# Cross-attention heads reworked into pairs, with the probability transpose moved from TensorE to a VectorE block transpose and a DRAM round trip

A Trainium2 kernel in raw Bass, reviewed for correctness before it was run.

## The reference

~~~python
import jax, jax.numpy as jnp
from jax import lax
import numpy as np
import math
D_MODEL = 2048
BATCH = 1
SEQ = 256
DEPTH = 1
PLE_DIM = 256
CHUNK = 128
SGU_GROUPS = 8
SGU_GROUP_DIM = 128
SGU_WIDTH = SGU_GROUPS * SGU_GROUP_DIM
SB_HEADS = 8
SB_HEAD_DIM = 128
SB_WIDTH = SB_HEADS * SB_HEAD_DIM
Q_BLOCK = 128
FFN_HIDDEN = ((8 * D_MODEL + 3 * 256 - 1) // (3 * 256)) * 256
EPS = 1e-6
IN_COLS = 2 * SGU_WIDTH + 3 * SB_WIDTH + 2 * D_MODEL
def rmsnorm(x, g):
    xf = x.astype(jnp.float32)
    y = xf * lax.rsqrt(jnp.mean(xf * xf, axis=-1, keepdims=True) + EPS)
    return (y * g.astype(jnp.float32)).astype(x.dtype)
def chunked_spatial_gating(u, v, w_s, b_s):
    B, S, G, C = v.shape
    tri = jnp.tril(jnp.ones((CHUNK, CHUNK), dtype=w_s.dtype))
    ws = w_s * tri[None]
    vc = v.reshape(B, S // CHUNK, CHUNK, G, C)
    mixed = jnp.einsum('gts,bnsgc->bntgc', ws, vc)
    mixed = mixed + jnp.transpose(b_s)[None, None, :, :, None]
    return u * mixed.reshape(B, S, G, C)
def stick_breaking_attention(q, k, v):
    B, S, H, Dh = q.shape
    nb = S // Q_BLOCK
    scale = Dh ** -0.5
    qf = jnp.transpose(q, (0, 2, 1, 3))
    kf = jnp.transpose(k, (0, 2, 1, 3))
    vf = jnp.transpose(v, (0, 2, 1, 3))
    key_pos = jnp.arange(S, dtype=jnp.int32)
    def one_block(blk):
        start = blk * Q_BLOCK
        qi = lax.dynamic_slice_in_dim(qf, start, Q_BLOCK, axis=2)
        z = jnp.einsum('bhqd,bhkd->bhqk', qi, kf).astype(jnp.float32) * scale
        q_pos = start + jnp.arange(Q_BLOCK, dtype=jnp.int32)
        strict = key_pos[None, :] < q_pos[:, None]
        log_beta = jax.nn.log_sigmoid(z)
        log_1m = jnp.where(strict, jax.nn.log_sigmoid(-z), jnp.zeros_like(z))
        tail = lax.cumsum(log_1m, axis=3, reverse=True) - log_1m
        w = jnp.where(strict, jnp.exp(log_beta + tail), jnp.zeros_like(z))
        return jnp.einsum('bhqk,bhkd->bhqd', w.astype(vf.dtype), vf)
    out = lax.map(one_block, jnp.arange(nb, dtype=jnp.int32))
    out = jnp.transpose(out, (1, 0, 3, 2, 4))
    return out.reshape(B, S, H, Dh)
def first_inputs(seed: int = 0) -> dict:
    key = jax.random.key(seed)
    ks = jax.random.split(key, 20)
    f = jnp.float32
    def nrm(k, shape, fan_in):
        return jax.random.normal(k, shape, f) * (fan_in ** -0.5)
    def gain(k, shape):
        return 1.0 + 0.05 * jax.random.normal(k, shape, f)
    return {
        "x": jax.random.normal(ks[0], (BATCH, SEQ, D_MODEL), f),
        "p": jax.random.normal(ks[1], (DEPTH, BATCH, SEQ, PLE_DIM), f),
        "attn_norm_g": gain(ks[2], (DEPTH, D_MODEL)),
        "w_in": nrm(ks[3], (DEPTH, D_MODEL, IN_COLS), D_MODEL),
        "sgu_norm_g": gain(ks[4], (DEPTH, SGU_GROUPS, SGU_GROUP_DIM)),
        "w_s": nrm(ks[5], (DEPTH, SGU_GROUPS, CHUNK, CHUNK), CHUNK),
        "b_s": 1.0 + 0.1 * jax.random.normal(ks[6], (DEPTH, SGU_GROUPS, CHUNK), f),
        "q_norm_g": gain(ks[7], (DEPTH, SB_HEAD_DIM)),
        "k_norm_g": gain(ks[8], (DEPTH, SB_HEAD_DIM)),
        "w_up_a": nrm(ks[9], (DEPTH, SGU_WIDTH, D_MODEL), SGU_WIDTH),
        "w_up_b": nrm(ks[10], (DEPTH, SB_WIDTH, D_MODEL), SB_WIDTH),
        "w_o": nrm(ks[11], (DEPTH, D_MODEL, D_MODEL), D_MODEL),
        "ffn_norm_g": gain(ks[12], (DEPTH, D_MODEL)),
        "w_ffn_in": nrm(ks[13], (DEPTH, D_MODEL, 2 * FFN_HIDDEN), D_MODEL),
        "w_ffn_out": nrm(ks[14], (DEPTH, FFN_HIDDEN, D_MODEL), FFN_HIDDEN),
        "ple_norm_g": gain(ks[15], (DEPTH, D_MODEL)),
        "w_ple_gate": nrm(ks[16], (DEPTH, D_MODEL, D_MODEL), D_MODEL),
        "w_ple": nrm(ks[17], (DEPTH, PLE_DIM, D_MODEL), PLE_DIM),
    }
def first_block(x, p, attn_norm_g, w_in, sgu_norm_g, w_s, b_s, q_norm_g, k_norm_g,
              w_up_a, w_up_b, w_o, ffn_norm_g, w_ffn_in, w_ffn_out,
              ple_norm_g, w_ple_gate, w_ple):
    B, S, D = x.shape
    c0 = SGU_WIDTH
    c1 = c0 + SGU_WIDTH
    c2 = c1 + SB_WIDTH
    c3 = c2 + SB_WIDTH
    c4 = c3 + SB_WIDTH
    c5 = c4 + D_MODEL
    for i in range(DEPTH):
        h = rmsnorm(x, attn_norm_g[i])
        proj = h @ w_in[i]
        u = proj[..., :c0]
        v_sgu = proj[..., c0:c1]
        q = proj[..., c1:c2]
        k = proj[..., c2:c3]
        v_att = proj[..., c3:c4]
        g_a = proj[..., c4:c5]
        g_b = proj[..., c5:]
        u = jax.nn.gelu(u).reshape(B, S, SGU_GROUPS, SGU_GROUP_DIM)
        v_sgu = rmsnorm(jax.nn.gelu(v_sgu).reshape(B, S, SGU_GROUPS, SGU_GROUP_DIM), sgu_norm_g[i])
        y_a = chunked_spatial_gating(u, v_sgu, w_s[i], b_s[i]).reshape(B, S, SGU_WIDTH)
        q = rmsnorm(q.reshape(B, S, SB_HEADS, SB_HEAD_DIM), q_norm_g[i])
        k = rmsnorm(k.reshape(B, S, SB_HEADS, SB_HEAD_DIM), k_norm_g[i])
        v_att = v_att.reshape(B, S, SB_HEADS, SB_HEAD_DIM)
        y_b = stick_breaking_attention(q, k, v_att).reshape(B, S, SB_WIDTH)
        merged = jax.nn.sigmoid(g_a) * (y_a @ w_up_a[i]) + jax.nn.sigmoid(g_b) * (y_b @ w_up_b[i])
        x = x + merged @ w_o[i]
        h = rmsnorm(x, ffn_norm_g[i])
        hid = h @ w_ffn_in[i]
        gate = hid[..., :FFN_HIDDEN]
        up = hid[..., FFN_HIDDEN:]
        x = x + (jax.nn.silu(gate) * up) @ w_ffn_out[i]
        ple = p[i] @ w_ple[i]
        x = x + jax.nn.sigmoid(rmsnorm(x, ple_norm_g[i]) @ w_ple_gate[i]) * ple
    return x
N_MEM = 256
D_MIX = D_MODEL
D_CONV = 3 * D_MIX // 8
D_POOL = 3 * D_MIX // 8
D_XATT = D_MIX // 4
CONV_HEAD_DIM = 128
CONV_HEADS = D_CONV // CONV_HEAD_DIM
CONV_WIDTH = 3
POOL_WINDOWS = (2, 4, 8, 16)
POOL_GROUPS = len(POOL_WINDOWS)
POOL_GROUP_DIM = D_POOL // POOL_GROUPS
XATT_HEADS = 4
XATT_HEAD_DIM = D_XATT // XATT_HEADS
D_FF = ((8 * D_MODEL // 3 + 255) // 256) * 256
FFN_CONV_WIDTH = 3
D_IN = 3 * D_CONV + D_POOL + D_XATT
def rmsnorm_2(x, g):
    xf = x.astype(jnp.float32)
    y = xf * lax.rsqrt(jnp.mean(xf * xf, axis=-1, keepdims=True) + EPS)
    return (y * g.astype(jnp.float32)).astype(x.dtype)
def causal_dwconv(u, w):
    k = w.shape[0]
    s = u.shape[1]
    up = jnp.pad(u, ((0, 0), (k - 1, 0), (0, 0)))
    out = w[k - 1] * u
    for j in range(k - 1):
        out = out + w[j] * up[:, j:j + s]
    return out
def causal_pool_minus_self(v):
    s = v.shape[1]
    vf = v.astype(jnp.float32)
    c = jnp.pad(jnp.cumsum(vf, axis=1), ((0, 0), (1, 0), (0, 0), (0, 0)))
    t = jnp.arange(s, dtype=jnp.float32)[None, :, None]
    outs = []
    for g, k in enumerate(POOL_WINDOWS):
        cg = c[:, :, g]
        hi = cg[:, 1:]
        lo = jnp.pad(cg[:, :s + 1 - k], ((0, 0), (k - 1, 0), (0, 0)))
        cnt = jnp.minimum(t + 1.0, float(k))
        outs.append((hi - lo) / cnt - vf[:, :, g])
    return jnp.stack(outs, axis=2).astype(v.dtype)
def second_inputs(seed: int = 0) -> dict:
    key = jax.random.key(seed)
    ks = jax.random.split(key, 18)
    f32 = jnp.float32
    nrm = lambda k, shape, scale: (jax.random.normal(k, shape, f32) * scale)
    gain = lambda k, shape: 1.0 + 0.05 * jax.random.normal(k, shape, f32)
    L = DEPTH
    return {
        "x": jax.random.normal(ks[0], (BATCH, SEQ, D_MODEL), f32),
        "mem": jax.random.normal(ks[1], (BATCH, N_MEM, D_MODEL), f32),
        "g_mix": gain(ks[2], (L, D_MODEL)),
        "g_mem": gain(ks[3], (L, D_MODEL)),
        "w_in": nrm(ks[4], (L, D_MODEL, D_IN), D_MODEL ** -0.5),
        "conv_w": nrm(ks[5], (L, CONV_WIDTH, D_CONV), CONV_WIDTH ** -0.5),
        "pool_w": nrm(ks[6], (L, POOL_GROUPS, POOL_GROUP_DIM, POOL_GROUP_DIM), POOL_GROUP_DIM ** -0.5),
        "pool_scale": gain(ks[7], (L, D_POOL)),
        "w_kv": nrm(ks[8], (L, D_MODEL, 2 * D_XATT), D_MODEL ** -0.5),
        "w_out": nrm(ks[9], (L, D_MIX, D_MODEL), D_MIX ** -0.5),
        "g_ffn": gain(ks[10], (L, D_MODEL)),
        "w_up": nrm(ks[11], (L, D_MODEL, 2 * D_FF), D_MODEL ** -0.5),
        "ffn_conv_w": nrm(ks[12], (L, FFN_CONV_WIDTH, 2 * D_FF), FFN_CONV_WIDTH ** -0.5),
        "ffn_conv_b": nrm(ks[13], (L, 2 * D_FF), 0.01),
        "w_down": nrm(ks[14], (L, D_FF, D_MODEL), D_FF ** -0.5),
        "g_final": gain(ks[15], (D_MODEL,)),
    }
def second_block(x, mem, g_mix, g_mem, w_in, conv_w, pool_w, pool_scale, w_kv, w_out,
              g_ffn, w_up, ffn_conv_w, ffn_conv_b, w_down, g_final):
    b, s, _ = x.shape
    split_pts = [D_CONV, 2 * D_CONV, 3 * D_CONV, 3 * D_CONV + D_POOL]
    att_scale = 1.0 / math.sqrt(XATT_HEAD_DIM)
    for l in range(DEPTH):
        h = rmsnorm_2(x, g_mix[l])
        z = h @ w_in[l]
        cb, cc, cx, pv, q = jnp.split(z, split_pts, axis=-1)
        conv_out = cb * causal_dwconv(cc * cx, conv_w[l])
        pooled = causal_pool_minus_self(pv.reshape(b, s, POOL_GROUPS, POOL_GROUP_DIM))
        pool_out = jnp.einsum('bsgc,gcd->bsgd', pooled, pool_w[l]).reshape(b, s, D_POOL)
        pool_out = pool_out * pool_scale[l]
        m = rmsnorm_2(mem, g_mem[l])
        kv = m @ w_kv[l]
        k, v = jnp.split(kv, 2, axis=-1)
        k = k.reshape(b, N_MEM, XATT_HEADS, XATT_HEAD_DIM)
        v = v.reshape(b, N_MEM, XATT_HEADS, XATT_HEAD_DIM)
        qh = q.reshape(b, s, XATT_HEADS, XATT_HEAD_DIM)
        scores = jnp.einsum('bshd,bmhd->bhsm', qh, k).astype(jnp.float32) * att_scale
        probs = jax.nn.softmax(scores, axis=-1).astype(x.dtype)
        att = jnp.einsum('bhsm,bmhd->bshd', probs, v).reshape(b, s, D_XATT)
        mix = jnp.concatenate([conv_out, pool_out, att], axis=-1)
        x = x + mix @ w_out[l]
        h = rmsnorm_2(x, g_ffn[l])
        u = causal_dwconv(h @ w_up[l], ffn_conv_w[l]) + ffn_conv_b[l]
        gate, val = jnp.split(u, 2, axis=-1)
        x = x + (jax.nn.silu(gate) * val) @ w_down[l]
    return rmsnorm_2(x, g_final)
def setup_inputs(seed=0):
    out = dict(first_inputs(seed))
    for name, value in second_inputs(seed + 1).items():
        if name != "x":
            out[name + "_2"] = value
    return out
def reference(
    x, p, attn_norm_g, w_in, sgu_norm_g, w_s, b_s, q_norm_g, k_norm_g, w_up_a, w_up_b, w_o,
    ffn_norm_g, w_ffn_in, w_ffn_out, ple_norm_g, w_ple_gate, w_ple, mem_2, g_mix_2, g_mem_2,
    w_in_2, conv_w_2, pool_w_2, pool_scale_2, w_kv_2, w_out_2, g_ffn_2, w_up_2, ffn_conv_w_2,
    ffn_conv_b_2, w_down_2, g_final_2,
):
    x = first_block(
        x, p, attn_norm_g, w_in, sgu_norm_g, w_s, b_s, q_norm_g, k_norm_g, w_up_a, w_up_b, w_o,
        ffn_norm_g, w_ffn_in, w_ffn_out, ple_norm_g, w_ple_gate, w_ple,
    )
    return second_block(
        x, mem_2, g_mix_2, g_mem_2, w_in_2, conv_w_2, pool_w_2, pool_scale_2, w_kv_2, w_out_2,
        g_ffn_2, w_up_2, ffn_conv_w_2, ffn_conv_b_2, w_down_2, g_final_2,
    )
_drawn_inputs = setup_inputs
def setup_inputs(seed=0):
    import zlib
    import numpy as np
    out = dict(_drawn_inputs(seed))
    spreads = {}
    factors = {'sgu_norm_g': 4.246,
     'q_norm_g': 6.023,
     'k_norm_g': 6.213,
     'ple_norm_g': 6.022,
     'g_mem_2': 8.0,
     'pool_scale_2': 8.798,
     'ffn_conv_b_2': 26.861,
     'g_ffn_2': 5.13}
    for name, (base, spread) in spreads.items():
        noise = np.random.default_rng([zlib.crc32(name.encode()), seed]).standard_normal(out[name].shape)
        drawn = base * np.exp(spread * noise) if base else spread * noise
        out[name] = __import__('jax').numpy.asarray(drawn.astype(out[name].dtype))
    for name, factor in factors.items():
        out[name] = (out[name] * factor).astype(out[name].dtype)
    return out
~~~

## The kernel before

This version passed the check below.

Parts that the change does not touch are left out, as marked.

~~~python
from contextlib import ExitStack
import numpy as np
import concourse.bass as bass
from concourse import mybir
P = 128
T = 256
D = 2048
FF = 5632
KF = FF // P
EPS = 1e-6
RAW = 4
RING = 4
WARM = 12
HALVED = 3
G = 1024
ALU = mybir.AluOpType
ACT = mybir.ActivationFunctionType
F32 = mybir.dt.float32
FR = mybir.dt.float32r
AX_X = mybir.AxisListType.X
GAINS = (
    ("attn", 16), ("gq", 1), ("gk", 1), ("sgu", 8), ("ffn", 16), ("ple", 16), ("mix", 16), ("mem", 16),
# ... lines 23 to 25 left out
COL = {}
for _name, _n in GAINS:
    COL[_name] = sum(n for _, n in GAINS[:len(COL)])
NCONST = sum(n for _, n in GAINS)
POOL_TILES = ((0, 0), (0, 1), (1, 0), (1, 1), (1, 2), (2, 1), (2, 2))
MIX_ORDER = (12, 14, 0, 6, 8, 10, 2, 4)
class Queue:
    def __init__(self, sem):
        self.sem = sem
        self.n = 0
        self.ops = []
        self.waited = {}
    def wait(self, tokens):
        for token in tokens:
            if token is None:
                continue
            if isinstance(token, list):
                self.wait(token)
                continue
            sem, value = token
            if self.waited.get(sem.name, 0) < value:
                self.waited[sem.name] = value
                self.ops.append(lambda e, s=sem, v=value: e.wait_ge(s, v))
    def do(self, fn, *tokens):
        self.wait(tokens)
        self.n += 1
        self.ops.append(lambda e: fn(e).then_inc(self.sem, 1))
        return (self.sem, self.n)
    def plain(self, fn, *tokens):
        self.wait(tokens)
# ... lines 56 to 59 left out
class Loads:
    def __init__(self, queue):
        self.queue = queue
        self.count = {}
    def load(self, sem, dst, src, *tokens):
        self.count[sem.name] = self.count.get(sem.name, 0) + 16
        self.queue.plain(lambda e: e.dma_start(dst, src).then_inc(sem, 16), *tokens)
        return (sem, self.count[sem.name])
class Parts:
    def __init__(self, hi, lo, n):
        self.hi = hi
        self.lo = lo
        self.ready = [None] * n
class Chunk:
    def __init__(self, kind, after):
        self.kind = kind
        self.after = after
        self.drained = []
        self.last = None
        self.done = None
def two_block_kernel(nc, t, out):
    with ExitStack() as ctx:
        def sem(name):
            return ctx.enter_context(nc.semaphore(name))
        place = [(nc.sbuf_base + 63) // 64 * 64]
        def reserve(nbytes):
            at = place[0]
            place[0] += nbytes
            return at
        def view(name, shape, offset, dt=F32):
            return nc.alloc_sbuf_tensor_at(name, shape, dt, offset=offset)
        ps = ctx.enter_context(nc.psum_tensor("ps", [P, 8, 512], F32))
        o_raw = reserve(RAW * 4096)
        o_wh = reserve(RING * 4096)
        o_wl = reserve(RING * 4096)
        o_x = reserve(16384)
        o_a = reserve(32768)
        o_b = reserve(90112)
        o_c = reserve(2560)
        o_m = reserve(1536)
        o_r = reserve(3072)
        o_s = reserve(256)
        o_t = reserve(8192)
        o_i = reserve(512)
        o_y = reserve(4096)
        o_z = reserve(4096)
        assert NCONST * 4 <= 2560 and place[0] <= nc.sbuf_usable_end
        raw = view("raw", [P, RAW, G], o_raw)
        wh = view("wh", [P, RING, G], o_wh, FR)
        wl = view("wl", [P, RING, G], o_wl, FR)
        X = view("X", [P, 2, D], o_x)
        cst = view("cst", [P, NCONST + 1], o_c)
        mats_r = view("mats", [P, 3, P], o_m, FR)
        mats = mats_r[:].bitcast(F32)
        stat = view("stat", [P, 64], o_r)
        part = view("part", [P, T], o_r + 2048)
        small = view("small", [P, 64], o_s)
        tmp = view("tmp", [P, 2048], o_t)
        ident = view("ident", [P, P], o_i)
        Y = view("Y", [P, 1024], o_y)
        Z = view("Z", [P, 1024], o_z)
        YQ = Y.rearrange("p (q g c j) -> p q g c j", q=4, g=2, c=4)
        ZT = Z.rearrange("p (a g c j) -> p c g a j", a=4, g=2, c=4)
        ZA = Z.rearrange("p (a e) -> p a e", a=4)
        TA = tmp[:, 0:1024]
        ST = TA.rearrange("p (b c) -> p b c", b=2)
        TB = tmp[:, 1024:2048]
        strict = mats[:, 2, :]
        SUMS = stat[:, 0:8].rearrange("p (b n) -> p b n", b=2)
        HS = stat[:, 8:16]
        HV = stat[:, 16:24]
        HW = stat[:, 24:32]
        HR = stat[:, 32:40]
        RT = small[:, 0:2]
        RTM = small[:, 2:4]
        SS = small[:, 4:20]
        gqs = cst[:, NCONST:NCONST + 1]
        one = stat[:, 40:41]
        vt = small[:, 20:22]
        wt = small[:, 22:24]
        SV = small[:, 32:48]
        SW = small[:, 48:64]
        mx = small[:, 24:26]
        nb = small[:, 26:28]
        sums = small[:, 28:30]
        rinv = small[:, 30:32]
        def parts(name, off_hi, off_lo, n):
            return Parts(view(name + "_hi", [P, n, T], off_hi, FR), view(name + "_lo", [P, n, T], off_lo, FR), n)
        h1 = parts("h1", o_a, o_a + 16384, 16)
        x1g = parts("x1g", o_a, o_a + 16384, 16)
        x2g = parts("x2g", o_a, o_a + 16384, 16)
        x4g = parts("x4g", o_a, o_a + 16384, 16)
        K = 1024
        U = view("U", [P, 8, T], o_b)
        VS = view("VS", [P, 2, 1024], o_b + 8 * K)
        WS = view("WS", [P, 8, P], o_b + 16 * K)
        BS = view("BS", [P, 8, P], o_b + 20 * K)
        rows1 = [view(f"rows1{i}", [P, 2, 512], o_b + (24 + 4 * i) * K) for i in range(2)]
        XT = view("XT", [P, 16, T], o_b + 32 * K)
        TH = view("TH", [P, 384], o_r + 1024, FR)
        TL = view("TL", [P, 384], o_t, FR)
        warm = view("warm", [P, P], o_b + 60 * K)
        mats_in = view("mats_in", [P, 3, P], o_b + 73 * K)
        tri = view("tri", [P, P], o_b + 72 * K)
        SG = view("SG", [P, 8, 2, 512], o_b)
        merged = parts("merged", o_b, o_b + 16 * K, 16)
        ya = parts("ya", o_b + 32 * K, o_b + 40 * K, 8)
        yb = parts("yb", o_b + 48 * K, o_b + 56 * K, 8)
        QN = view("QN", [P, 8, T], o_b + 64 * K)
        KN = view("KN", [P, 8, T], o_b + 72 * K)
        VA = view("VA", [P, 2, 1024], o_b + 80 * K)
        act1 = parts("act1", o_b, o_b + 44 * K, KF)
        act2 = parts("act2", o_b, o_b + 44 * K, KF)
        x3g = parts("x3g", o_b, o_b + 16 * K, 16)
        MR = view("MR", [P, 16, T], o_b + 32 * K)
        mix = parts("mix", o_b + 32 * K, o_b + 48 * K, 16)
        mg = parts("mg", o_b + 48 * K, o_b + 64 * K, 16)
        PR = view("PR", [P, 2, T], o_b + 80 * K)
        pp = parts("pp", o_b + 82 * K, o_b + 84 * K, 2)
        Z1 = view("Z1", [P, 10, T], o_b + 64 * K)
        KX = view("KX", [P, 4, T], o_a + 28 * K)
        VX = view("VX", [P, 2, 512], o_b + 80 * K)
        Z2 = view("Z2", [P, 12, T], o_a)
        pool = parts("pool", o_a + 16384, o_a + 16384 + 6 * K, 6)
        rows2 = view("rows2", [P, 2, 512], o_b + 84 * K)
        GF = view("GF", [P, D], o_a)
        FW = view("FW", [P, 4, T], o_b + 40 * K)
        s_slot = [sem(f"s_slot{i}") for i in range(RAW)]
        s_half = [sem(f"s_half{i}") for i in range(HALVED)]
        s_in = [sem(f"s_in{i}") for i in range(8)]
        s_attn, s_cst, s_mats, s_misc, s_late, s_mem, s_out, s_ident, s_x, s_gf = (sem(n) for n in (
            "s_attn", "s_cst", "s_mats", "s_misc", "s_late", "s_mem", "s_out", "s_ident", "s_x", "s_gf"))
        s_turn = [sem(f"s_turn{i}") for i in range(4)]
        s_rows = [sem(f"s_rows{i}") for i in range(2)]
        rows_out = nc.dram_tensor("rows", (2, P, 1024), F32, kind="Internal").ap()
        sp = Queue(sem("s_sp"))
        pe = Queue(sem("s_pe"))
        act = Queue(sem("s_act"))
        dve = Queue(sem("s_dve"))
        gp = Queue(sem("s_gp"))
        loads = Loads(sp)
        early = Loads(act)
        moves = Loads(gp)
        def gain(name, i):
            return cst[:, COL[name] + i:COL[name] + i + 1]
        granules = []
        todo = {}
        def at(step, fn):
            todo.setdefault(step, []).append(fn)
        def new_chunk(kind, after, bank=None):
            chunk = Chunk(kind, after)
            if bank is None:
                chunk.before = chunks[-2] if len(chunks) > 1 else None
# ... lines 213 to 218 left out
        def add_granules(chunk, src, operand, order, index, i0, i1):
            for i in range(i0, i1):
                granules.append((chunk, src[index, i], operand, order[i], i == 0, i == len(order) - 1))
            if i1 == len(order):
                chunk.last = len(granules) - 1
                if chunk.after is not None:
                    at(chunk.last + RING, lambda s=chunk.last + RING: chunk.after(s, chunk))
        def gemm_chunk(src, kind, operand, order, after=None, index=0, bank=None):
            chunk = new_chunk(kind, after, bank)
            add_granules(chunk, src, operand, order, index, 0, len(order))
            return chunk
        def gemm_pair(src, operand, order, afters, cuts=(0, 6, 8), within=None, then=(None, None)):
            pair = [new_chunk("N", after) for after in afters]
            for i0, i1 in zip(cuts, cuts[1:]):
                for n in range(2):
                    add_granules(pair[n], src, operand, order, n, i0, i1)
# ... lines 235 to 241 left out
        def banks(chunk):
            b = chunk.bank
            return ps[:, b, :], ps[:, b + 1, :]
        def fold(sq, first, *tokens):
            k = dve.do(lambda e: e.tensor_tensor(sq[:, 0:512], sq[:, 0:512], sq[:, 512:1024], ALU.add), *tokens)
            if first:
                return dve.do(lambda e: e.tensor_tensor(part[:], sq[:, 0:T], sq[:, T:2 * T], ALU.add), k,
                              part_tok.get("pe"), part_tok.get("inv"))
            k = dve.do(lambda e: e.tensor_tensor(sq[:, 0:T], sq[:, 0:T], sq[:, T:2 * T], ALU.add), k)
            return dve.do(lambda e: e.tensor_tensor(part[:], part[:], sq[:, 0:T], ALU.add), k)
# ... lines 252 to 308 left out
        part_tok = {}
        def stage_rows(chunk, dst, scale, *tokens):
            tok = [act.do(lambda e, b=b: e.activation(dst[:, b, :], banks(chunk)[b], ACT.Copy, scale=scale[:, b:b + 1]),
                          chunk.done, *tokens) for b in range(2)]
# ... lines 313 to 315 left out
        def turn(step, src, *tokens):
# ... lines 317 to 323 left out
            back = []
            def bring():
                for q in range(4):
                    back[:] = [moves.load(s_turn[n % 4], ZA[32 * q:32 * q + 32],
# ... lines 328 to 381 left out
        LSET = "natural_log_exp_and_others"
# ... lines 383 to 386 left out
        t_one = dve.do(lambda e: e.memset(one, 1.0))
        pe.wait([t_zero, t_one])
        for i in range(WARM):
            pe.plain(lambda e: e.matmul(ps[:, 0, 0:P], warm[:], warm[:], start=True, stop=True))
# ... lines 391 to 414 left out
        def constants():
            act.wait([got_mats["cst"]])
            dve.wait([got_mats["cst"]])
            got_mats["mats"] = act.do(lambda e: e.copy(mats_r[:], mats_in[:]), got_mats["raw"])
            got_mats["gq"] = dve.do(lambda e: e.tensor_scalar(gqs, gain("gq", 0), float(P) ** -0.5, None, ALU.mult))
# ... lines 420 to 423 left out
        def after_vsgu(n):
            def after(s, chunk):
# ... lines 426 to 429 left out
                def z():
                    for b in range(2):
                        tok.append(act.do(lambda e, b=b: e.activation(VS[:, b, sl], banks(chunk)[b],
                                                                      ACT.Gelu_apprx_tanh, scale=RT[:, b:b + 1]),
                                          chunk.done, norm1["tok"]))
                    chunk.drained = list(tok)
# ... lines 436 to 438 left out
                def a():
                    g["sq"] = act.do(lambda e: e.activation(TA.rearrange("p (b c) -> p b c", b=2), VS[:, :, sl],
                                                            ACT.Square), tok)
                def b():
                    k = dve.do(lambda e: e.tensor_reduce(ss, TA.rearrange("p (g c) -> p g c", c=P), AX_X, ALU.add),
                               g["sq"])
                    g["s"] = dve.do(lambda e: e.tensor_scalar(sv, ss, 1.0 / P, EPS, ALU.mult, ALU.add), k)
# ... lines 446 to 460 left out
        def after_u(n):
            def after(s, chunk):
                rows = rows1[n]
                g = {}
                def a():
                    g["u"] = [act.do(lambda e, b=b: e.activation(rows[:, b, :], banks(chunk)[b], ACT.Gelu_apprx_tanh,
                                                                 scale=RT[:, b:b + 1]), chunk.done, norm1["tok"])
                              for b in range(2)]
                    chunk.drained = g["u"]
                def b():
                    g["t"] = turn(s + 1, rows, g["u"])
                    rows_tok[n] = turned["rows"]
                def c():
                    u_tok[n] = turned["z"] = [act.do(lambda e, h=h: e.copy(tiles(U[:, 4 * n:4 * n + 4, :])[:, :, h],
                                                                           ZT[:, :, h]), g["t"]) for h in range(2)]
                a()
                at(s + 1, b)
                at(s + 8, c)
            return after
        rows_tok = {}
        def load_sgu():
            loads.load(s_misc, WS[:], t["ws"])
            loads.load(s_misc, tri[:], t["tri"])
            got_mats["ident"] = loads.load(s_ident, ident[:], t["ident"])
            got_mats["ws"] = loads.load(s_misc, BS[:], t["bs"].partition_broadcast(P))
        def mask_ws():
            got_mats["wsm"] = dve.do(lambda e: e.tensor_tensor(WS[:], WS[:], tri[:].unsqueeze(1).broadcast_to([P, 8, P]),
                                                               ALU.mult), got_mats["ws"])
        at(20, mask_ws)
        bank_free = {4: None, 5: None, 6: None, 7: None}
        def sgu_pair(step, q):
            bk = 6 + q % 2
            g = {}
            def a():
                for i in range(2):
                    for b in range(2):
                        gg = 2 * q + i
                        g["mm"] = pe.do(lambda e, i=i, b=b, gg=gg: e.matmul(
                            ps[:, bk, i * T + b * P:i * T + b * P + P], VS[:, b, gg * P:(gg + 1) * P], WS[:, gg, :],
                            start=True, stop=True), vs_tok[q // 2], got_mats["wsm"], bank_free[bk])
            def b():
                g["y"] = []
                for i in range(2):
                    gg = 2 * q + i
                    m = TA[:, i * T:(i + 1) * T].rearrange("p (b t) -> p b t", b=2)
                    tok = dve.do(lambda e, i=i, gg=gg, m=m: e.scalar_tensor_tensor(
                        m, ps[:, bk, i * T:(i + 1) * T].rearrange("p (b t) -> p b t", b=2), gain("sgu", gg),
                        BS[:, gg, :].unsqueeze(1).broadcast_to([P, 2, P]), ALU.mult, ALU.add), g["mm"])
                    bank_free[bk] = tok
                    g["y"].append(dve.do(lambda e, i=i, gg=gg: e.tensor_tensor(U[:, gg, :], U[:, gg, :],
                                                                               TA[:, i * T:(i + 1) * T], ALU.mult),
                                         tok, u_tok[q // 2]))
            def c():
                g["hi"] = act.do(lambda e: e.copy(ya.hi[:, 2 * q:2 * q + 2, :], U[:, 2 * q:2 * q + 2, :]), g["y"])
            def d():
                tok = dve.do(lambda e: e.tensor_tensor(ya.lo[:, 2 * q:2 * q + 2, :], U[:, 2 * q:2 * q + 2, :],
                                                       ya.hi[:, 2 * q:2 * q + 2, :].bitcast(F32), ALU.subtract), g["hi"])
                ya.ready[2 * q] = ya.ready[2 * q + 1] = tok
            at(step, a)
            at(step + 1, b)
            at(step + 2, c)
            at(step + 3, d)
        def after_qk(dst, g_ap, n):
            def after(s, chunk):
                rows = rows1[n]
                g = {}
                def a():
                    g["sq"] = [act.do(lambda e, b=b: e.activation(TB[:, 512 * b:512 * b + 512], banks(chunk)[b],
                                                                  ACT.Square, scale=RT[:, b:b + 1]),
                                      chunk.done, part_tok["tb"]) for b in range(2)]
                def b():
                    k = dve.do(lambda e: e.tensor_reduce(HS, TB.rearrange("p (g c) -> p g c", c=P), AX_X, ALU.add), g["sq"])
                    part_tok["tb"] = k
                    g["s"] = dve.do(lambda e: e.tensor_scalar(HV, HS, 1.0 / P, EPS, ALU.mult, ALU.add), k)
# ... lines 535 to 594 left out
        LT = tmp[:, 0:384]
        def head(step, h):
            base = 384 + 768 * (h % 2)
            LB = tmp[:, base:base + 384]
            LM = tmp[:, base + 384:base + 768]
# ... lines 600 to 603 left out
            g = {}
            def f0():
                pe.do(lambda e: e.matmul(ps[:, 4, 0:256], KN[:, h, 0:P], QN[:, h, :], start=True, stop=True),
                      qk_tok, bank_free[4], got_mats["mats"])
                g["z"] = pe.do(lambda e: e.matmul(ps[:, 4, 256:384], KN[:, h, P:T], QN[:, h, P:T], start=True, stop=True))
            def f1():
                act.plain(lambda e: e.preload_act_table_set(LSET))
                g["a"] = act.do(lambda e: e.activation(LT, z, ACT.Abs), g["z"], qk_tok, head_tok.get("lt"), head_tok.get("t"))
                g["e"] = act.do(lambda e: e.activation(LT, LT, ACT.Exp, scale=-1.0), g["a"])
                g["l"] = act.do(lambda e: e.activation(LT, LT, ACT.Ln, bias=1.0), g["e"])
            def f2():
                g["lb"] = dve.do(lambda e: e.scalar_tensor_tensor(LB, z, 0.0, LT, ALU.min, ALU.subtract),
                                 g["l"], g["z"], head_tok.get(("o", h - 2)))
# ... lines 617 to 622 left out
            def f2b():
                g["lo"] = dve.do(lambda e: e.tensor_tensor(TL[:], LM, TH[:].bitcast(F32), ALU.subtract), g["hi"])
            def f3():
                pe.wait([g["lo"], bank_free[5]])
                for dst, m, src in ((slice(0, T), 1, slice(0, T)), (slice(P, T), 0, slice(T, 384)),
                                    (slice(T, 384), 1, slice(T, 384))):
# ... lines 629 to 632 left out
                head_tok["t"] = g["t"]
            def f4():
                g["arg"] = dve.do(lambda e: e.tensor_tensor(LB, tail, LB, ALU.add), g["t"])
                bank_free[5] = g["arg"]
            def f5():
                g["w"] = act.do(lambda e: e.activation(LM, LB, ACT.Exp), g["arg"], g["t"])
            def f6():
                g["wm"] = dve.do(lambda e: e.tensor_tensor(blocks, blocks, mask2, ALU.mult), g["w"])
            def f7():
# ... lines 642 to 752 left out
        for n in range(2, 4):
            gemm_chunk(t["w_ple_gate"], "N", x2g, pairs16, after_pgate(n), n)
            ple_product(n)
        z_tok = {}
        conv_tok = {}
        def after_z(name, uses, scale, norm):
            def after(s, chunk):
                g = {}
                def a():
                    g["st"] = stage_rows(chunk, rows2, scale, norm["tok"], rows2_tok.get("free"))
                def b():
                    g["t"] = turn(s + 1, rows2, g["st"])
                    rows2_tok["free"] = turned["rows"]
                def c():
                    z_tok[name] = []
                    turned["z"] = []
                    for i, (what, j) in enumerate(uses):
# ... lines 770 to 779 left out
                        else:
                            for h in range(2):
                                tok = act.do(lambda e, i=i, what=what, j=j, h=h: e.copy(
                                    tiles(what[:, j:j + 2, :])[:, :, h], ZT[:, 2 * i:2 * i + 2, h]), g["t"])
                            z_tok[name].append(tok)
                        turned["z"].append(tok)
                at(s, a)
# ... lines 787 to 790 left out
        for j, step in enumerate((5, 10, 18, 30)):
            spread(late_at + step, j, MR, lambda: got_mats["mr"], "mem", mg, lambda: out1.done, normm)
        kv_tok = {}
        def after_vx(s, chunk):
            kv_tok["v"] = [act.do(lambda e, b=b: e.activation(VX[:, b, :], banks(chunk)[b], ACT.Copy,
                                                              scale=RTM[:, b:b + 1]), chunk.done, normm["tok"])
                           for b in range(2)]
            chunk.drained = list(kv_tok["v"])
        gemm_chunk(t["w_kv"], "N", mg, pairs16, after_z(99, ((KX, 0), (KX, 2)), RTM, normm), 0)
        kv_last = gemm_chunk(t["w_kv"], "N", mg, pairs16, after_vx, 1)
        CW = Z2[:, 0:6, :]
        CU = Z2[:, 6:12, :]
        z_first = (((Z1, 0), (Z1, 2)), ((Z1, 4), (Z1, 6)), ((Z1, 8), ("u", 0)))
        first_z = [gemm_chunk(t["w_in2"], "N", x3g, pairs16, after_z(n, z_first[n], RT, norm4), n) for n in range(3)]
        x_at = first_z[0].last + RING + 9
        pool_at = first_z[2].last + RING + 9
        SC = float(P) ** -0.5
        xt_tok = {}
        def xhead(step, h):
            pr = TA[:, 0:512]
            pt = TA[:, 512:1024]
            g = {}
            def f0():
                for b in range(2):
                    g["z"] = pe.do(lambda e, b=b: e.matmul(ps[:, 4, b * T:(b + 1) * T], Z1[:, h, b * P:(b + 1) * P],
                                                           KX[:, h, :], start=True, stop=True),
                                   z_tok[0], z_tok[99], bank_free[4])
            def f1():
                m = dve.do(lambda e: e.tensor_reduce(mx, ps[:, 4, :].rearrange("p (b m) -> p b m", b=2), AX_X, ALU.max),
                           g["z"])
                n_ = dve.do(lambda e: e.tensor_scalar(nb, mx, -SC, None, ALU.mult), m, xt_tok.get("e"))
                for b in range(2):
                    g["e"] = act.do(lambda e, b=b: e.activation(pr[:, b * T:(b + 1) * T], ps[:, 4, b * T:(b + 1) * T],
                                                                ACT.Exp, bias=nb[:, b:b + 1], scale=SC,
                                                                accum_out=sums[:, b:b + 1]),
                                    n_, xt_tok.get("t"), xt_tok.get("r"))
                bank_free[4] = xt_tok["e"] = g["e"]
            def f2():
                r_ = dve.do(lambda e: e.reciprocal(rinv, sums), g["e"])
                xt_tok["r"] = r_
                for b in range(2):
                    g["p"] = dve.do(lambda e, b=b: e.tensor_scalar(pr[:, b * T:(b + 1) * T], pr[:, b * T:(b + 1) * T],
                                                                   rinv[:, b:b + 1], None, ALU.mult), r_)
            def f3():
                for m in range(2):
                    for b in range(2):
                        g["t"] = pe.do(lambda e, m=m, b=b: e.transpose(
                            ps[:, 5, m * T + b * P:m * T + b * P + P], pr[:, b * T + m * P:b * T + m * P + P], ident[:]),
                            g["p"], bank_free[5], got_mats["ident"])
                xt_tok["t"] = g["t"]
            def f4():
                g["c"] = dve.do(lambda e: e.tensor_copy(pt, ps[:, 5, :]), g["t"], xt_tok.get("o"))
                bank_free[5] = g["c"]
            def f5():
                for m in range(2):
                    g["o"] = pe.do(lambda e, m=m: e.matmul(ps[:, 5, 0:T], VX[:, m, h * P:(h + 1) * P],
                                                           pt[:, m * T:(m + 1) * T], start=m == 0, stop=m == 1),
                                   g["c"], kv_tok["v"], bank_free[5])
                xt_tok["o"] = g["o"]
            def f6():
                hi = dve.do(lambda e: e.tensor_copy(mix.hi[:, 12 + h, :], ps[:, 5, 0:T]), g["o"])
                mix.ready[12 + h] = dve.do(lambda e: e.tensor_tensor(mix.lo[:, 12 + h, :], ps[:, 5, 0:T],
                                                                     mix.hi[:, 12 + h, :].bitcast(F32), ALU.subtract), hi)
                bank_free[5] = mix.ready[12 + h]
            for i, f in zip((0, 1, 3, 5, 6, 8, 9), (f0, f1, f2, f3, f4, f5, f6)):
                at(step + i, f)
        for h in range(4):
            xhead(x_at + 7 * h, h)
        W1 = TB[:, 0:T]
        W2 = TB[:, T:2 * T]
        scr = part[:, 0:16]
        pt_tok = {}
        def pool_tile(step, i):
            v = Z1[:, 4 + i, :]
            flags = {0: (), 1: ("m4",), 2: ("m4",), 3: ("m4", "m8"), 4: ("m4", "m8", "m16"), 5: ("m4", "m8", "m16")}[i]
            g = {}
            def a():
                k0 = dve.do(lambda e: e.tensor_tensor(W1[:, 1:], v[:, 1:], v[:, 0:T - 1], ALU.add),
                            z_tok[1], z_tok[2], part_tok["tb"], pt_tok.get(i - 1))
                g["k"] = [k0, dve.do(lambda e: e.tensor_copy(W1[:, 0:1], v[:, 0:1]))]
                g["at"] = (W1, W2, 2)
                widen(flags[:1])
            def widen(which):
                for f in which:
                    src, dst, sh = g["at"]
                    g["k"] = [
# ... lines 877 to 880 left out
            def a3():
                src = g["at"][0]
                inv16 = cst[:, COL["inv16"] + 16 * i:COL["inv16"] + 16 * i + 16]
                k2 = dve.do(lambda e: e.tensor_tensor(scr, src[:, 0:16], inv16, ALU.mult), g["k"])
                k3 = dve.do(lambda e: e.scalar_tensor_tensor(v[:, 16:], src[:, 16:], gain("inv", i), v[:, 16:],
                                                             ALU.mult, ALU.subtract), g["k"])
                g["v"] = [k3, dve.do(lambda e: e.tensor_tensor(v[:, 0:16], scr, v[:, 0:16], ALU.subtract), k2)]
                pt_tok[i] = g["v"]
            def b():
                g["hi"] = act.do(lambda e: e.copy(pool.hi[:, i, :], v), g["v"], kv_last.done)
            def c():
                pool.ready[i] = dve.do(lambda e: e.tensor_tensor(pool.lo[:, i, :], v, pool.hi[:, i, :].bitcast(F32),
                                                                 ALU.subtract), g["hi"])
            at(step, a)
            at(step + 1, lambda: widen(flags[1:]))
# ... lines 896 to 900 left out
        def conv_taps(step, j):
            g = {}
            def a():
                g["o"] = act.do(lambda e: e.activation(CW[:, j, :], CU[:, j, :], ACT.Copy, scale=gain("conv", 12 + j)),
                                conv_tok[j])
            def b():
# ... lines 907 to 912 left out
        def conv_split(step, j):
            g = {}
            def a():
                g["hi"] = act.do(lambda e: e.copy(mix.hi[:, j:j + 2, :], CU[:, j:j + 2, :]), conv_tok[j])
            def b():
                mix.ready[j] = mix.ready[j + 1] = dve.do(lambda e: e.tensor_tensor(
# ... lines 919 to 952 left out
        def after_ffn2(n):
            def after(s, chunk):
                F = FW if n < 21 else TA.rearrange("p (k t) -> p k t", k=4)
                C = TB.rearrange("p (k t) -> p k t", k=4)
# ... lines 957 to 1063 left out
        def multiply(i, order=((0, 0), (0, 1), (1, 0), (1, 1))):
# ... lines 1065 to 1082 left out
            assert all(x is not None for x in need)
            pe.wait(need)
            mms = []
            if chunk.kind == "N":
# ... lines 1087 to 1107 left out
            for n, (dst, lhs, rhs, start, stop) in enumerate(mms[:-1]):
                if i < HALVED and n % 6 == 0:
                    pe.wait(halves[n // 6])
                def one(e, a=(dst, lhs, rhs), s=start, p=stop):
                    return e.matmul(*a, start=s, stop=p, skip_group_check=True)
# ... lines 1113 to 1179 left out
        def _(e):
            pe.run(e)
def tiles_of(x):
    return np.ascontiguousarray(x.T.reshape(-1, P, x.shape[0]).transpose(1, 0, 2))
def stream(w, order=None):
    k, n = w.shape
    v = w.reshape(k // 256, 2, P, n // 512, 512).transpose(3, 0, 2, 1, 4)
    if order is not None:
        v = v[:, list(order)]
    return np.ascontiguousarray(v).reshape(n // 512, k // 256, P, 1024)
def paired(w):
    k, n = w.shape
    return np.ascontiguousarray(w.reshape(k, 2, n // 512, 256).transpose(0, 2, 1, 3)).reshape(k, n)
def columns(v):
    return v.reshape(-1, P).T
def kernel(**inputs):
    import concourse.bacc as _bacc
    from concourse import mybir as _mybir
    from concourse.bass_utils import run_bass_kernel_spmd as _run
    i = {k: np.asarray(v) for k, v in inputs.items()}
    w_in = i["w_in"][0]
    cols = lambda a, b: w_in[:, a:b]
    w_in = np.concatenate([cols(1024, 2048), cols(0, 1024), cols(3072, 4096), cols(2048, 3072), cols(4096, 5120),
                           cols(5120, 9216)], axis=1)
    w2 = i["w_in_2"][0]
    tile = lambda base, j: w2[:, base + P * j:base + P * (j + 1)]
    cb, cc, cx = (lambda j: tile(0, j)), (lambda j: tile(768, j)), (lambda j: tile(1536, j))
    w2 = np.concatenate([w2[:, 3072:3584], w2[:, 2304:3072]] + [f(j) for j in range(6) for f in (cc, cx)] +
                        [cb(j) for j in range(6)], axis=1)
    pw = i["pool_w_2"][0]
    pool = np.zeros((2, 1, P, 1024), np.float32)
    for q in range(2):
        for wi, (a, c) in enumerate(POOL_TILES):
            for g in range(2):
                r0, r1 = max(P * a, 192 * g), min(P * a + P, 192 * g + 192)
                c0, c1 = max(P * c, 192 * g), min(P * c + P, 192 * g + 192)
                if r0 < r1 and c0 < c1:
                    pool[q, 0, r0 - P * a:r1 - P * a, P * wi + c0 - P * c:P * wi + c1 - P * c] = \
                        pw[2 * q + g, r0 - 192 * g:r1 - 192 * g, c0 - 192 * g:c1 - 192 * g]
    window = np.repeat(np.array([2, 4, 8, 16]), 192).reshape(6, P)
    count = np.minimum(np.arange(16)[None, None, :] + 1.0, window[:, :, None])
    cst = np.concatenate([
        columns(i["attn_norm_g"]), columns(i["q_norm_g"]), columns(i["k_norm_g"]), columns(i["sgu_norm_g"]),
        columns(i["ffn_norm_g"]), columns(i["ple_norm_g"]), columns(i["g_mix_2"]), columns(i["g_mem_2"]),
        columns(i["g_ffn_2"]), columns(i["conv_w_2"]), columns(i["pool_scale_2"]),
        columns(paired(i["ffn_conv_w_2"][0])), columns(paired(i["ffn_conv_b_2"])),
        (1.0 / window).astype(np.float32).T, (window >= 4).astype(np.float32).T, (window >= 8).astype(np.float32).T,
        (window >= 16).astype(np.float32).T,
        (1.0 / count).astype(np.float32).transpose(1, 0, 2).reshape(P, 96)], axis=1)
    r, c = np.arange(P)[:, None], np.arange(P)[None, :]
    arrays = {
        "x": np.ascontiguousarray(i["x"][0].reshape(2, P, D).transpose(1, 0, 2)), "gfin": i["g_final_2"],
        "xt": tiles_of(i["x"][0]), "p": tiles_of(i["p"][0, 0]), "mem": tiles_of(i["mem_2"][0]),
        "cst": np.ascontiguousarray(cst),
        "mats": np.ascontiguousarray(np.stack([np.ones((P, P)), r > c, r < c], axis=1).astype(np.float32)),
        "tri": (r <= c).astype(np.float32), "ident": (r == c).astype(np.float32),
        "ws": np.ascontiguousarray(i["w_s"][0].transpose(2, 0, 1)), "bs": np.ascontiguousarray(i["b_s"][0]),
        "w_in": stream(w_in), "w_up_a": stream(i["w_up_a"][0]), "w_up_b": stream(i["w_up_b"][0]),
        "w_o": stream(i["w_o"][0]), "w_ffn_in": stream(paired(i["w_ffn_in"][0])), "w_ffn_out": stream(i["w_ffn_out"][0]),
        "w_ple_gate": stream(i["w_ple_gate"][0]), "w_ple": stream(i["w_ple"][0]), "w_in2": stream(w2),
        "w_kv": stream(i["w_kv_2"][0]), "pool_w": pool,
        "w_out": stream(i["w_out_2"][0], [k // 2 for k in MIX_ORDER]),
        "w_up2": stream(paired(i["w_up_2"][0])), "w_down": stream(i["w_down_2"][0]),
    }
    nc = _bacc.Bacc("TRN2", target_bir_lowering=False, num_devices=1)
    t = {n: nc.dram_tensor("in_" + n, a.shape, _mybir.dt.from_np(a.dtype), kind="ExternalInput").ap()
         for n, a in arrays.items()}
    out = nc.dram_tensor("out_0", (P, 2, D), _mybir.dt.float32, kind="ExternalOutput").ap()
    two_block_kernel(nc, t, out)
    res = _run(nc, [{"in_" + n: a for n, a in arrays.items()}], core_ids=[0])
    y = res.results[0]["out_0"]
    return np.ascontiguousarray(y.transpose(1, 0, 2)).reshape(1, T, D)
~~~

## The change

The change processes the four cross-attention heads of the second block as two pairs instead of one at a time. Scores for a pair go to PSUM banks 4 and 5, and softmax rows for both heads share one 1024-column tile. That tile is transposed by 32x32 VectorE blocks into `YX`, stored to DRAM as `rows_x`, and read back into `ZX` so that its view `ZXT` is the transposed probabilities. The identity matrix, its load and the PE transposes disappear, and the outputs accumulate in banks 6 and 7.

~~~diff
--- before.py
+++ after.py
@@ -99,9 +99,8 @@
         o_m = reserve(1536)
         o_r = reserve(3072)
         o_s = reserve(256)
         o_t = reserve(8192)
-        o_i = reserve(512)
         o_y = reserve(4096)
         o_z = reserve(4096)
         assert NCONST * 4 <= 2560 and place[0] <= nc.sbuf_usable_end
         raw = view("raw", [P, RAW, G], o_raw)
@@ -114,9 +113,8 @@
         stat = view("stat", [P, 64], o_r)
         part = view("part", [P, T], o_r + 2048)
         small = view("small", [P, 64], o_s)
         tmp = view("tmp", [P, 2048], o_t)
-        ident = view("ident", [P, P], o_i)
         Y = view("Y", [P, 1024], o_y)
         Z = view("Z", [P, 1024], o_z)
         YQ = Y.rearrange("p (q g c j) -> p q g c j", q=4, g=2, c=4)
         ZT = Z.rearrange("p (a g c j) -> p c g a j", a=4, g=2, c=4)
@@ -138,12 +136,9 @@
         vt = small[:, 20:22]
         wt = small[:, 22:24]
         SV = small[:, 32:48]
         SW = small[:, 48:64]
-        mx = small[:, 24:26]
-        nb = small[:, 26:28]
-        sums = small[:, 28:30]
-        rinv = small[:, 30:32]
+        XS = [[small[:, c + 2 * k:c + 2 * k + 2] for k in range(4)] for c in (24, 4)]
         def parts(name, off_hi, off_lo, n):
             return Parts(view(name + "_hi", [P, n, T], off_hi, FR), view(name + "_lo", [P, n, T], off_lo, FR), n)
         h1 = parts("h1", o_a, o_a + 16384, 16)
         x1g = parts("x1g", o_a, o_a + 16384, 16)
@@ -180,18 +175,25 @@
         KX = view("KX", [P, 4, T], o_a + 28 * K)
         VX = view("VX", [P, 2, 512], o_b + 80 * K)
         Z2 = view("Z2", [P, 12, T], o_a)
         pool = parts("pool", o_a + 16384, o_a + 16384 + 6 * K, 6)
+        YX = view("YX", [P, 1024], o_a + 12 * K)
+        ZX = view("ZX", [P, 1024], o_b + 74 * K)
+        YXQ = YX.rearrange("p (q g c j) -> p q g c j", q=4, g=2, c=4)
+        ZXT = ZX.rearrange("p (a g c j) -> p c g a j", a=4, g=2, c=4)
+        ZXA = ZX.rearrange("p (a e) -> p a e", a=4)
         rows2 = view("rows2", [P, 2, 512], o_b + 84 * K)
         GF = view("GF", [P, D], o_a)
         FW = view("FW", [P, 4, T], o_b + 40 * K)
         s_slot = [sem(f"s_slot{i}") for i in range(RAW)]
         s_half = [sem(f"s_half{i}") for i in range(HALVED)]
         s_in = [sem(f"s_in{i}") for i in range(8)]
-        s_attn, s_cst, s_mats, s_misc, s_late, s_mem, s_out, s_ident, s_x, s_gf = (sem(n) for n in (
-            "s_attn", "s_cst", "s_mats", "s_misc", "s_late", "s_mem", "s_out", "s_ident", "s_x", "s_gf"))
+        s_attn, s_cst, s_mats, s_misc, s_late, s_mem, s_out, s_x, s_gf = (sem(n) for n in (
+            "s_attn", "s_cst", "s_mats", "s_misc", "s_late", "s_mem", "s_out", "s_x", "s_gf"))
         s_turn = [sem(f"s_turn{i}") for i in range(4)]
         s_rows = [sem(f"s_rows{i}") for i in range(2)]
+        s_xrows, s_xturn = sem("s_xrows"), sem("s_xturn")
+        rows_x = nc.dram_tensor("rows_x", (P, 1024), F32, kind="Internal").ap()
         rows_out = nc.dram_tensor("rows", (2, P, 1024), F32, kind="Internal").ap()
         sp = Queue(sem("s_sp"))
         pe = Queue(sem("s_pe"))
         act = Queue(sem("s_act"))
@@ -480,9 +482,8 @@
         rows_tok = {}
         def load_sgu():
             loads.load(s_misc, WS[:], t["ws"])
             loads.load(s_misc, tri[:], t["tri"])
-            got_mats["ident"] = loads.load(s_ident, ident[:], t["ident"])
             got_mats["ws"] = loads.load(s_misc, BS[:], t["bs"].partition_broadcast(P))
         def mask_ws():
             got_mats["wsm"] = dve.do(lambda e: e.tensor_tensor(WS[:], WS[:], tri[:].unsqueeze(1).broadcast_to([P, 8, P]),
                                                                ALU.mult), got_mats["ws"])
@@ -805,58 +806,70 @@
         x_at = first_z[0].last + RING + 9
         pool_at = first_z[2].last + RING + 9
         SC = float(P) ** -0.5
         xt_tok = {}
-        def xhead(step, h):
-            pr = TA[:, 0:512]
-            pt = TA[:, 512:1024]
+        def xpair(step, q):
+            rows = ST
+            back = []
             g = {}
-            def f0():
+            def scores():
+                for i in range(2):
+                    for b in range(2):
+                        g["z", i] = pe.do(lambda e, i=i, b=b: e.matmul(
+                            ps[:, 4 + i, b * T:(b + 1) * T], Z1[:, 2 * q + i, b * P:(b + 1) * P], KX[:, 2 * q + i, :],
+                            start=True, stop=True), z_tok[0], z_tok[99], bank_free[4 + i])
+            def weights(i):
+                top, shift, total, _ = XS[i]
+                z = ps[:, 4 + i, :]
+                m = dve.do(lambda e: e.tensor_reduce(top, z.rearrange("p (b m) -> p b m", b=2), AX_X, ALU.max), g["z", i])
+                n_ = dve.do(lambda e: e.tensor_scalar(shift, top, -SC, None, ALU.mult), m, xt_tok.get(("e", i)))
                 for b in range(2):
-                    g["z"] = pe.do(lambda e, b=b: e.matmul(ps[:, 4, b * T:(b + 1) * T], Z1[:, h, b * P:(b + 1) * P],
-                                                           KX[:, h, :], start=True, stop=True),
-                                   z_tok[0], z_tok[99], bank_free[4])
-            def f1():
-                m = dve.do(lambda e: e.tensor_reduce(mx, ps[:, 4, :].rearrange("p (b m) -> p b m", b=2), AX_X, ALU.max),
-                           g["z"])
-                n_ = dve.do(lambda e: e.tensor_scalar(nb, mx, -SC, None, ALU.mult), m, xt_tok.get("e"))
+                    g["e", i] = act.do(lambda e, b=b: e.activation(
+                        rows[:, b, i * T:(i + 1) * T], z[:, b * T:(b + 1) * T], ACT.Exp, bias=shift[:, b:b + 1], scale=SC,
+                        accum_out=total[:, b:b + 1]), n_, xt_tok.get("rows"), xt_tok.get(("r", i)))
+                bank_free[4 + i] = xt_tok["e", i] = g["e", i]
+            def divide(i):
+                _, _, total, inv = XS[i]
+                r_ = xt_tok["r", i] = dve.do(lambda e: e.reciprocal(inv, total), g["e", i])
                 for b in range(2):
-                    g["e"] = act.do(lambda e, b=b: e.activation(pr[:, b * T:(b + 1) * T], ps[:, 4, b * T:(b + 1) * T],
-                                                                ACT.Exp, bias=nb[:, b:b + 1], scale=SC,
-                                                                accum_out=sums[:, b:b + 1]),
-                                    n_, xt_tok.get("t"), xt_tok.get("r"))
-                bank_free[4] = xt_tok["e"] = g["e"]
-            def f2():
-                r_ = dve.do(lambda e: e.reciprocal(rinv, sums), g["e"])
-                xt_tok["r"] = r_
+                    g["p", i] = dve.do(lambda e, b=b: e.tensor_scalar(
+                        rows[:, b, i * T:(i + 1) * T], rows[:, b, i * T:(i + 1) * T], inv[:, b:b + 1], None, ALU.mult), r_)
+            def leave():
                 for b in range(2):
-                    g["p"] = dve.do(lambda e, b=b: e.tensor_scalar(pr[:, b * T:(b + 1) * T], pr[:, b * T:(b + 1) * T],
-                                                                   rinv[:, b:b + 1], None, ALU.mult), r_)
-            def f3():
-                for m in range(2):
-                    for b in range(2):
-                        g["t"] = pe.do(lambda e, m=m, b=b: e.transpose(
-                            ps[:, 5, m * T + b * P:m * T + b * P + P], pr[:, b * T + m * P:b * T + m * P + P], ident[:]),
-                            g["p"], bank_free[5], got_mats["ident"])
-                xt_tok["t"] = g["t"]
-            def f4():
-                g["c"] = dve.do(lambda e: e.tensor_copy(pt, ps[:, 5, :]), g["t"], xt_tok.get("o"))
-                bank_free[5] = g["c"]
-            def f5():
-                for m in range(2):
-                    g["o"] = pe.do(lambda e, m=m: e.matmul(ps[:, 5, 0:T], VX[:, m, h * P:(h + 1) * P],
-                                                           pt[:, m * T:(m + 1) * T], start=m == 0, stop=m == 1),
-                                   g["c"], kv_tok["v"], bank_free[5])
-                xt_tok["o"] = g["o"]
-            def f6():
-                hi = dve.do(lambda e: e.tensor_copy(mix.hi[:, 12 + h, :], ps[:, 5, 0:T]), g["o"])
-                mix.ready[12 + h] = dve.do(lambda e: e.tensor_tensor(mix.lo[:, 12 + h, :], ps[:, 5, 0:T],
-                                                                     mix.hi[:, 12 + h, :].bitcast(F32), ALU.subtract), hi)
-                bank_free[5] = mix.ready[12 + h]
-            for i, f in zip((0, 1, 3, 5, 6, 8, 9), (f0, f1, f2, f3, f4, f5, f6)):
-                at(step + i, f)
-        for h in range(4):
-            xhead(x_at + 7 * h, h)
+                    done = dve.do(lambda e, b=b: e.transpose(
+                        YXQ[:, :, b].rearrange("p q c j -> p c q j"),
+                        rows[:, b, :].rearrange("p (c q j) -> p c q j", c=4, q=4)), g["p", 0], g["p", 1], xt_tok.get("y"))
+                xt_tok["rows"] = done
+                g["there"] = xt_tok["y"] = moves.load(s_xrows, rows_x, YX[:], done)
+            def bring():
+                for i in range(4):
+                    back[:] = [moves.load(s_xturn, ZXA[32 * i:32 * i + 32],
+                                          rows_x[:, 256 * i:256 * i + 256].rearrange("(a i) e -> i a e", a=4),
+                                          g["there"], xt_tok.get("o"))]
+            def output():
+                for i in range(2):
+                    h = 2 * q + i
+                    for m in range(2):
+                        g["o", i] = pe.do(lambda e, i=i, m=m, h=h: e.matmul(
+                            ps[:, 6 + i, 0:T], VX[:, m, h * P:(h + 1) * P], ZXT[:, 2 * i + m], start=m == 0, stop=m == 1),
+                            back, kv_tok["v"], bank_free[6 + i])
+                xt_tok["o"] = g["o", 1]
+            def split(i):
+                h = 12 + 2 * q + i
+                hi = dve.do(lambda e: e.tensor_copy(mix.hi[:, h, :], ps[:, 6 + i, 0:T]), g["o", i])
+                mix.ready[h] = dve.do(lambda e: e.tensor_tensor(mix.lo[:, h, :], ps[:, 6 + i, 0:T],
+                                                                mix.hi[:, h, :].bitcast(F32), ALU.subtract), hi)
+                bank_free[6 + i] = mix.ready[h]
+            at(step, scores)
+            at(step + 5, leave)
+            at(step + 8, bring)
+            at(step + 12, output)
+            for i in range(2):
+                at(step + 1 + i, lambda i=i: weights(i))
+                at(step + 3 + i, lambda i=i: divide(i))
+                at(step + 13 + i, lambda i=i: split(i))
+        for q in range(2):
+            xpair(x_at + 1 + 8 * q, q)
         W1 = TB[:, 0:T]
         W2 = TB[:, T:2 * T]
         scr = part[:, 0:16]
         pt_tok = {}
@@ -1231,9 +1244,9 @@
         "x": np.ascontiguousarray(i["x"][0].reshape(2, P, D).transpose(1, 0, 2)), "gfin": i["g_final_2"],
         "xt": tiles_of(i["x"][0]), "p": tiles_of(i["p"][0, 0]), "mem": tiles_of(i["mem_2"][0]),
         "cst": np.ascontiguousarray(cst),
         "mats": np.ascontiguousarray(np.stack([np.ones((P, P)), r > c, r < c], axis=1).astype(np.float32)),
-        "tri": (r <= c).astype(np.float32), "ident": (r == c).astype(np.float32),
+        "tri": (r <= c).astype(np.float32),
         "ws": np.ascontiguousarray(i["w_s"][0].transpose(2, 0, 1)), "bs": np.ascontiguousarray(i["b_s"][0]),
         "w_in": stream(w_in), "w_up_a": stream(i["w_up_a"][0]), "w_up_b": stream(i["w_up_b"][0]),
         "w_o": stream(i["w_o"][0]), "w_ffn_in": stream(paired(i["w_ffn_in"][0])), "w_ffn_out": stream(i["w_ffn_out"][0]),
         "w_ple_gate": stream(i["w_ple_gate"][0]), "w_ple": stream(i["w_ple"][0]), "w_in2": stream(w2),
~~~

## The check

The check is the build for the chip, then a run in the instruction-level simulator with its race detector on. The run must end, and the outputs must be finite and agree with the reference within bounds. The ways it can end:

A. it passes
B. a data race: two accesses to the same memory (SBUF, PSUM or DRAM) that nothing orders, a PSUM bank conflict among them
C. a semaphore race: a wait that different increments can meet, or an increment or clear that is not ordered with a wait and can change what the wait sees
D. deadlock or hang: instructions wait on each other for ever, whether the build finds the cycle, the simulator stops, or the run times out
E. NaN or inf turns up in an output or on the way
F. wrong values: finite, but they differ from the reference by more than the check allows
G. a read of memory that was never written or still holds another tile's data, or an access out of bounds
H. the build refuses the kernel: no space, an operand or instruction that the hardware rules do not allow, or a check of the builder such as low-precision accumulation
I. the chip stops the program with an error

## The review, before the run

**Space.** `YX` covers o_a 12–16K, between `Z2` (0–12K) and `pool` (from 16K). `ZX` covers o_b 74–78K, between `Z1` (64–74K) and `VX` (from 80K). Their bytes earlier held `x2g.hi` and `mg.lo`. PE read both before the score matmuls, on which every new write depends. Later owners (`x4g`, `act2.lo`) come after PE work that follows `output`. `XS[1]` reuses columns 4–11 of `small`, which lie in `SS`, whose visible use is the much earlier SGU stage.

**Layout.** The block transpose gives `YX[32a+i, q, b, c, j] = rows[32a+j, b, 128c+32q+i]`. `bring` moves it to partition `32q+i`, so `ZXT[:, c]` is column tile c with tokens ordered (g, a, j). Head i, memory block m sits at columns `i*T + 128m`, hence `c = 2*i + m`, as written. `VX[:, m, ...]` has the same memory rows on its partitions. All of `rows`, `YX` and `ZX` is written before it is read.

**`rows` (TA).** ACT writes it after `n_`, which follows all earlier DVE work. `divide` waits for `g["e", i]`, and `leave` waits for both `g["p", ...]`. Pair 1's Exp waits for `xt_tok.get("rows")`, the last transpose of pair 0. `shift` and `total` are guarded by the ("e", i) and ("r", i) tokens.

**`YX` and `ZX`.** Pair 1's transposes wait for `xt_tok.get("y")`, the first store. Pair 1's `bring` waits for `xt_tok.get("o")`, pair 0's last output matmul.

**`rows_x`.** This place deserves the least trust. There is one DRAM buffer, and pair 1's store names only `done`, not pair 0's read-back. With s0 = x_at+1, `leave` of pair 1 runs at s0+8+5 = s0+13, the same step as pair 0's `split(0)`. `xpair(0)` registers first, and `at` appends, so `split(0)` precedes on the DVE queue. It waits for `g["o", 0]`, whose PE matmul waited for `back`. Thus `done` implies that all four reads landed. This path holds if a step's list runs in order.

**Semaphores.** `s_xrows` reaches 16, then 32. The second store is issued only after gp and DVE have both passed the wait for 16. `s_xturn` gets 4 × 16 per pair. Waits at 64 and 128 need every increment so far, and the second batch is issued only after PE passed 64. The Trainium skill's DMA page says only the full count means landed data, and the full count is what PE waits for.

**PSUM.** Banks 4 and 5 are released by `g["e", i]`, after the DVE reduce that precedes it. Banks 6 and 7 are released by `mix.ready[h]`. Pair 1's `split` runs at x_at+22 and x_at+23, while pool work only begins at x_at+16 and needs several steps per tile. A pool product on banks 6 and 7 would therefore follow on both PE and DVE. The hidden chunk code is not visible, so some risk remains. Each accumulation has `start=m == 0`, with no other matmul between in its bank.

**Deadlock.** Every wait names a token created earlier in build order, and each queue runs in that order, so there is no cycle. Each of `mix.ready[12..15]` is set earlier than before (the last at x_at+23 rather than x_at+30), so the `need` assertion is no tighter.

**Build.** The matmul's moving operand now has free shape (2, 4, 32), strides 128, 256, 1, against a flat 256-column output. Counts agree, and three free dims fit a 4-D pattern. A shape check in the builder is the only doubt. No visible line still uses `ident`, `mx`, `nb`, `sums` or `rinv`. Loop variables in the lambdas are bound by defaults or by per-call scopes.

**Numerics.** The transpose only moves bits. The maximum shift, the sums and fp32 products are unchanged.

Chances: A 85, B 6, C 1, D 1, E 0.5, F 2, G 1, H 3, I 0.5.

Forecast: A

## The result

The version passed the check. It also gave the right result on a Trainium2 chip.

## Which parts matter

Each of these was run through the same check:

- the change without its part at lines 103 to 103 (from `o_i = reserve(512)`) of the kernel before: passed the check

## Why

The result covers the whole version. The one run with a part left out kept `o_i = reserve(512)` and also passed, so dropping that reservation is not needed for a pass. The reasons below come from reading the code.

**`rows_x`, one DRAM buffer for two pairs.** Pair 0 starts at step `x_at + 1` and pair 1 at `x_at + 9`. Pair 0's `bring` is at `x_at + 9`, its `output` at `x_at + 13` and its `split(0)` at `x_at + 14`. Pair 1's `leave` is also at `x_at + 14`.

`moves.load(s_xrows, rows_x, YX[:], done)` names no read-back. The order comes through other queues. `at` appends, and `xpair(0)` registers first, so `split(0)` is queued on VectorE before pair 1's transposes. `split(0)` waits for `g["o", 0]`, and the matmul behind that token waited for `back`. `done` therefore follows all four reads.

A spacing of 7 in `xpair(x_at + 1 + 8 * q, q)` would put pair 1's `leave` at `x_at + 13`, ahead of `split(0)`. By the visible lines, nothing would then hold the second store behind the first read-back, which points to a DRAM race (not run).

**Store, then read.** Each read in `bring` waits for `g["there"]`. Both transfers use the gp queue, but the Trainium skill's page "DMA: Bandwidth & Descriptors" says that a shared queue does not order a dependent read. Without the token, the read could return old bytes (not run).

**`back` keeps one token.** `back[:] = [...]` leaves only the last of four, with value 64 for pair 0 and 128 for pair 1. Four loads of 16 make 64, so a wait for that sum needs every increment. Pair 1's loads also wait for `xt_tok.get("o")`, so no later increment can fill the count early, and `ZX` is not overwritten under a matmul.

**`YX` and `rows`.** Pair 1's transposes wait for `xt_tok.get("y")`, the first store. Pair 1's Exp waits for `xt_tok.get("rows")`, the last transpose of pair 0. `shift` and `total` are guarded by `("e", i)` and `("r", i)`.

**PSUM.** In banks 4 and 5 the scalar engine's Exp waits for `n_`, which VectorE issues after its reduction of the same bank. The next scores wait for the Exp through `bank_free[4 + i]`. In banks 6 and 7, `bank_free[6 + i] = mix.ready[h]` holds the next output matmul until both VectorE reads are done.

**Layout.** The block transpose puts `rows[32a+j, b, 128c+32q+i]` at `YX[32a+i, q, b, c, j]`. `bring` carries it to partition `32q+i`, and `ZXT[:, c]` lists tokens as `128b+32a+j`. Head `i` and memory block `m` begin at column `256i+128m`, which is tile `2 * i + m`. Writing `2 * m + i` would pair probabilities with the wrong value rows and give finite wrong numbers (not run).

**Placement.** `YX` fills the gap between `Z2`, which ends at 12K of `o_a`, and `pool` at 16K. `ZX` sits between `Z1`, which ends at 74K of `o_b`, and `VX` at 80K.

The evidence does not test any single wait, the spacing of 8, or the moved banks alone. The bank used by the pool products is in left-out lines.

## On a chip

This version also gave the right result on a Trainium2 chip, so for this version the simulator's pass was borne out there. The result does not say how many runs that was, and nothing shown varies the timing of the DMA round trip. On that point the argument rests on the code's waits for full counts and on the queue order traced above; the DMA page says that a semaphore value below the full count does not tell which bytes have landed.

## The review in hindsight

The forecast was right. The deciding step was the trace of `rows_x`: it noticed that the second store names only `done`, then found the path through `split(0)`, the output matmul and `back`, and checked that `xpair(0)` registers first within the shared step.

One statement in the deadlock paragraph is wrong: "Each of `mix.ready[12..15]` is set earlier than before". In the old code head 0 finished at `x_at + 9`, while the new `split(0)` of pair 0 runs at `x_at + 14`, so `mix.ready[12]` is set later. The conclusion survives, because `MIX_ORDER` steps in twos and each granule spans 256 rows, so tiles 12 and 13 belong to one granule. That pair was complete at `x_at + 16` before and is complete at `x_at + 15` now. Tiles 14 and 15 move from `x_at + 30` to `x_at + 23`. Counting each head separately would have shown this.

The doubt it kept about banks 6 and 7 was fair, since the pool products' lines are left out.

## What to carry to other kernels

When a scratch buffer in DRAM is used again, find what orders the next store behind the previous read-back; if no token names it, follow the path through the other queues and count the steps that make it hold. Do not count on a shared DMA queue for that order; look for a wait on the read-back's completion semaphore at its full count, and check that the store really comes after that wait. When several loads share one semaphore and only the last token is kept, check that its value is the sum of all of them and that no later load can fill the count early. When a schedule is regrouped, work out the new ready step of every item, and of every group that is consumed together.
